# A change to a kernel

A Trainium2 kernel in raw Bass. Each change is traced through the code before it is run; then its result is given, and at the end why.

## The inputs

From the reference program:

~~~python
D_MODEL = 1024
BATCH = 1
SEQ = 256
DEPTH = 2
DEC_BATCH = 8
DEC_SEQ = 8
PAST_LEN = 2048
PAGE_SIZE = 128
MIX_WIDTH = D_MODEL
A_WIDTH = MIX_WIDTH // 2
B_WIDTH = MIX_WIDTH - A_WIDTH
CHUNK_A = 128
A_HEADS = 4
A_HEAD_DIM = A_WIDTH // A_HEADS
B_EXPAND = 128
B_HEADS = B_WIDTH // B_EXPAND
B_DK = B_EXPAND
B_DV = B_WIDTH // B_HEADS
B_QK = B_HEADS * B_DK
CHUNK_B = 64
IN_COLS = 2 * A_WIDTH + 2 * B_QK + 2 * B_WIDTH
SPLITS = [A_WIDTH, 2 * A_WIDTH, 2 * A_WIDTH + B_QK, 2 * A_WIDTH + 2 * B_QK, 2 * A_WIDTH + 2 * B_QK + B_WIDTH]
D_FF = 2816
N_EXPERTS = 8
TOP_K = 2
N_DENSE = (DEPTH + 1) // 2
N_MOE = DEPTH // 2
ALPHA = (2.0 * DEPTH) ** 0.25
BETA = (8.0 * DEPTH) ** -0.25
LN_EPS = 1e-5
RMS_EPS = 1e-6
kernel_name = "hymba_gmlp_hgrn2_deepnorm_adaln_moe_step"
_drawn_inputs = setup_inputs
def setup_inputs(seed: int = 0) -> dict:
    key = jax.random.key(seed)
    ks = jax.random.split(key, 32)
    def nrm(k, shape, scale):
        return jax.random.normal(k, shape, jnp.float32) * scale
    d = D_MODEL
    gate_offset = jnp.concatenate([jnp.zeros((2 * d,), jnp.float32), jnp.ones((d,), jnp.float32),
                                   jnp.zeros((2 * d,), jnp.float32), jnp.ones((d,), jnp.float32)])
    return {
        'x_prompt': nrm(ks[0], (BATCH, SEQ, d), 1.0),
        'x_sample': nrm(ks[1], (DEC_BATCH, DEC_SEQ, d), 1.0),
        'state_hgrn': nrm(ks[2], (DEPTH, DEC_BATCH, B_HEADS, B_DK, B_DV), 0.5),
        'c_prompt': nrm(ks[3], (BATCH, d), 1.0),
        'c_sample': nrm(ks[4], (DEC_BATCH, d), 1.0),
        'w_ada': nrm(ks[5], (DEPTH, d, 6 * d), 0.2 * d ** -0.5),
        'b_ada': nrm(ks[6], (DEPTH, 6 * d), 0.02) + gate_offset,
        'w_in': nrm(ks[7], (DEPTH, d, IN_COLS), d ** -0.5),
        'w_out': nrm(ks[8], (DEPTH, MIX_WIDTH, d), BETA * MIX_WIDTH ** -0.5),
        'a_ln_w': 1.0 + nrm(ks[9], (DEPTH, A_WIDTH), 0.02),
        'a_ln_b': nrm(ks[10], (DEPTH, A_WIDTH), 0.02),
        'a_ws': nrm(ks[11], (DEPTH, A_HEADS, CHUNK_A, CHUNK_A), CHUNK_A ** -0.5),
        'a_bs': 1.0 + nrm(ks[12], (DEPTH, A_HEADS, CHUNK_A), 0.02),
        'lb_logits': nrm(ks[13], (DEPTH, B_QK), 0.5),
        'b_norm_w': 1.0 + nrm(ks[14], (DEPTH, B_DV), 0.02),
        'ln1_w': 1.0 + nrm(ks[15], (DEPTH, d), 0.02),
        'ln1_b': nrm(ks[16], (DEPTH, d), 0.02),
        'ln2_w': 1.0 + nrm(ks[17], (DEPTH, d), 0.02),
        'ln2_b': nrm(ks[18], (DEPTH, d), 0.02),
        'w_ff_gate': nrm(ks[19], (N_DENSE, d, D_FF), d ** -0.5),
        'w_ff_up': nrm(ks[20], (N_DENSE, d, D_FF), d ** -0.5),
        'w_ff_down': nrm(ks[21], (N_DENSE, D_FF, d), BETA * D_FF ** -0.5),
        'w_router': nrm(ks[22], (N_MOE, d, N_EXPERTS), d ** -0.5),
        'e_gate': nrm(ks[23], (N_MOE, N_EXPERTS, d, D_FF), d ** -0.5),
        'e_up': nrm(ks[24], (N_MOE, N_EXPERTS, d, D_FF), d ** -0.5),
        'e_down': nrm(ks[25], (N_MOE, N_EXPERTS, D_FF, d), BETA * D_FF ** -0.5),
    }
def setup_inputs(seed=0):
    import zlib
    import numpy as np
    out = dict(_drawn_inputs(seed))
    spreads = {}
    factors = {'a_ln_w': 8.018, 'a_ln_b': 8.204, 'a_bs': 4.836, 'b_norm_w': 6.038}
    for name, (base, spread) in spreads.items():
        noise = np.random.default_rng([zlib.crc32(name.encode()), seed]).standard_normal(out[name].shape)
        drawn = base * np.exp(spread * noise) if base else spread * noise
        out[name] = __import__('jax').numpy.asarray(drawn.astype(out[name].dtype))
    for name, factor in factors.items():
        out[name] = (out[name] * factor).astype(out[name].dtype)
    return out
~~~

## The kernel

This version passes the check below. Parts that the changes do not touch are left out, as marked.

~~~python
from contextlib import ExitStack
import concourse.bass as bass
from concourse import mybir
ALU = mybir.AluOpType
ACT = mybir.ActivationFunctionType
AX = mybir.AxisListType
F32 = mybir.dt.float32
F32R = mybir.dt.float32r
I32 = mybir.dt.int32
P = 128
class Signal:
    def __init__(self, sem, per=1, base=0):
        self.sem, self.per, self.base = sem, per, base
    def at(self, turn, i=0):
        return turn * self.per + (self.base + i + 1)
def hybrid_trunk(nc, x_prompt, x_sample, state_hgrn, c_prompt, c_sample, w_ada, b_ada, w_in, w_out,
# ... lines 17 to 19 left out
    D = x_prompt.shape[2]
# ... lines 21 to 23 left out
    T = TP + TS
    DEPTH = w_ada.shape[0]
    KD = D // P
    H = a_ws.shape[1]
    AW = H * P
    NE = w_router.shape[2]
    DFF = w_ff_gate.shape[2]
# ... lines 31 to 35 left out
    NT = len(TILES)
    CW = 256
    SLOT = KD * CW
    NFC = DFF // CW
# ... lines 40 to 42 left out
    WIN_ORDER = [6, 7, 4, 5, 8, 9, 2, 3, 0, 1, 10, 11]
# ... lines 44 to 47 left out
    RAW, SPL = 4, 3
# ... lines 49 to 52 left out
    MOE_ORDER = [("gate", 0), ("up", 0)]
# ... lines 54 to 56 left out
    NMC = len(MOE_ORDER)
# ... lines 58 to 66 left out
    for n, key in enumerate(stream):
# ... lines 68 to 72 left out
    NSPLIT = len(split_index)
    SKIP = -NMC % (RAW * SPL)
    assert (NMC + SKIP) % RAW == 0 and NMC % SPL == 0
    MOE_RAW0 = len(stream)
    with ExitStack() as ctx:
        def sb(name, shape, dt=F32, c=ctx):
            return c.enter_context(nc.sbuf_tensor(name, shape, dt))
        def signal(name, per=1, base=0):
            return Signal(ctx.enter_context(nc.semaphore(name)), per, base)
        raw = sb("raw_ring", [P, RAW, SLOT])
        w_hi = sb("w_hi", [P, SPL, SLOT], F32R)
        w_lo = sb("w_lo", [P, SPL, SLOT], F32R)
# ... lines 85 to 87 left out
        ident = sb("ident", [P, P])
        ones = sb("ones", [P, P])
        before = sb("before", [P, P])
# ... lines 91 to 116 left out
            S = sb("S", [P, H, T], c=c1)
# ... lines 118 to 131 left out
        with ExitStack() as c2:
            hf = sb("hf", [P, KD, T], c=c2)
            accT = sb("accT", [P, KD, T], c=c2)
            tok_hi = sb("tok_hi", [P, NT, D], F32R, c=c2)
            tok_lo = sb("tok_lo", [P, NT, D], F32R, c=c2)
            G = sb("G", [P, NT, NE, P], F32R, c=c2)
            GT = sb("GT", [P, NE, T], F32R, c=c2)
            y_hi = sb("y_hi", [P, D], F32R, c=c2)
            y_lo = sb("y_lo", [P, D], F32R, c=c2)
            sil = sb("sil", [P, 2 * T], c=c2)
            aa = sb("aa", [P, 2 * T], c=c2)
# ... lines 143 to 145 left out
            wslot = sb("wslot", [P, NE], c=c2)
            cnt = sb("cnt", [P, 16], c=c2)
            rounds_i = sb("rounds_i", [P, 1], I32, c=c2)
            yf = hf[:, 0:4, :].rearrange("p k t -> p (k t)")[:, 0:D]
            xg_hi, xg_lo = (a[:].rearrange("p k t -> p (k t)")[:, 0:KD * P].rearrange("p (k t) -> p k t", k=KD)
                            for a in (act_hi, act_lo))
            aT_hi, aT_lo = (a[:].rearrange("p k t -> p (k t)")[:, KD * P:KD * P + 2 * P]
# ... lines 153 to 159 left out
        bank = [ctx.enter_context(nc.psum_tensor(f"bank{i}", [P, 512], F32)) for i in range(8)]
# ... lines 161 to 168 left out
        raw_in = [signal(f"raw_in{i}") for i in range(RAW)]
        hi_ready = signal("hi_ready")
        lo_ready = signal("lo_ready")
# ... lines 172 to 245 left out
        GT_mm = signal("GT_mm", NE)
        GT_read = signal("GT_read", NE)
        wsl_mm = signal("wsl_mm")
        wsl_ready = signal("wsl_ready")
        gx_mm = signal("gx_mm", 2)
        xg_hi_ready = signal("xg_hi_ready", 2)
        xg_lo_ready = signal("xg_lo_ready", 2)
        eg_mm = signal("eg_mm", NFC)
        eg_read = signal("eg_read", NFC)
        eu_mm = signal("eu_mm", NFC)
        ea_ready = signal("ea_ready", NFC)
        eT_mm = signal("eT_mm", NFC)
        ea_hi = signal("ea_hi", NFC)
        ea_lo = signal("ea_lo", NFC)
        ed_mm = signal("ed_mm", NFC)
# ... lines 261 to 264 left out
        sc_read = signal("sc_read", KD, base=1)
# ... lines 266 to 283 left out
        def slot_as(buf, s, kind):
            if kind == "down":
                return buf[:, s, :].rearrange("p (j n) -> p j n", n=D)
            return buf[:, s, :].rearrange("p (k n) -> p k n", n=CW)
        def moe_raw(j):
            step = SKIP + j
            s = (MOE_RAW0 + step) % RAW
            use = sum(1 for i in range(j) if (MOE_RAW0 + SKIP + i) % RAW == s)
            per = sum(1 for i in range(NMC) if (MOE_RAW0 + SKIP + i) % RAW == s)
            return s, use, per
        RAW_USES = [sum(1 for n in range(MOE_RAW0) if n % RAW == s) for s in range(RAW)]
        @block.sync
        def _(sp):
# ... lines 297 to 306 left out
            for n, key in enumerate(stream):
                if n >= RAW:
# ... lines 309 to 311 left out
                    else:
                        sp.wait_ge(lo_ready.sem, split_index[old] + 1)
                sp.dma_start(slot_as(raw, n % RAW, key[0]), chunk_source(*key)).then_inc(raw_in[n % RAW].sem, 16)
            sp.wait_ge(rounds_ready.sem, 1)
            rounds = sp.value_load(rounds_i[0:1, 0:1], min_val=1, max_val=NT)
            with sp.Fori(0, rounds) as rd:
                with sp.Fori(0, NE) as e:
                    it = sp.snap(rd * NE + e)
                    for j, (kind, c) in enumerate(MOE_ORDER):
# ... lines 321 to 325 left out
                        sp.wait_ge(lo_ready.sem, it * NMC + (NSPLIT + old + 1))
# ... lines 327 to 329 left out
                        sp.dma_start(slot_as(raw, s, kind), w).then_inc(raw_in[s].sem, 16)
# ... lines 331 to 402 left out
        def loaded(eng, n):
            eng.wait_ge(raw_in[n % RAW].sem, 16 * (n // RAW + 1))
        def chunk_end(key):
            kind, l, c = key
            if kind == "win":
                w = WIN_ORDER.index(c)
                tiles = sum(NT if WIN_ORDER[v] // 2 in (1, 4) else 2 for v in range(w + 1))
                return proj.sem, proj.at(l, tiles - 1)
            if kind == "wout":
                return wo_mm.sem, wo_mm.at(l, 2 * c + 1)
            if kind == "gate":
                return g_mm.sem, g_mm.at(c, 1)
            if kind == "up":
                return u_mm.sem, u_mm.at(c, 1)
            return d_mm.sem, d_mm.at(c, KD - 1)
        def moe_end(j, it):
            kind, c = MOE_ORDER[j]
            s_ = {"gate": eg_mm, "up": eu_mm, "down": ed_mm}[kind]
            return s_.sem, s_.at(it, c)
# ... lines 422 to 427 stand in the diff
        def _(pe):
            def split_mm(out, xh, xl, wh, wl, start, stop, w_moves=False):
                if w_moves:
                    pe.matmul(out, xh, wh, start=start, stop=False)
                    pe.matmul(out, xh, wl, start=False, stop=False)
                    return pe.matmul(out, xl, wh, start=False, stop=stop)
                pe.matmul(out, wh, xh, start=start, stop=False)
                pe.matmul(out, wh, xl, start=False, stop=False)
                return pe.matmul(out, wl, xh, start=False, stop=stop)
            def ada(l, c):
                n = stream.index(("ada", l, c))
                loaded(pe, n)
# ... lines 440 to 445 left out
                w = slot_as(raw, n % RAW, "ada")
# ... lines 447 to 452 left out
            def split_chunk(key):
                i = split_index[key]
                pe.wait_ge(lo_ready.sem, i + 1)
                return [slot_as(b, i % SPL, key[0]) for b in (w_hi, w_lo)]
            n_proj = [0]
            def win(l, w):
                wh, wl = split_chunk(("win", l, WIN_ORDER[w]))
# ... lines 460 to 462 left out
                for m in range(NT if tok else 2):
# ... lines 464 to 466 left out
                    for kk in range(KD):
# ... lines 468 to 471 left out
                        else:
                            cols = slice(m * P, (m + 1) * P)
# ... lines 474 to 518 left out
            for l in range(DEPTH):
# ... lines 520 to 605 left out
                for c in range(NWO):
                    wh, wl = split_chunk(("wout", l, c))
                    for m in range(2):
# ... lines 609 to 611 left out
                        cols = slice(m * P, (m + 1) * P)
# ... lines 613 to 619 left out
                if l == 0:
                    for kind, c in FFN_ORDER:
                        wh, wl = split_chunk((kind, 0, c))
# ... lines 623 to 636 left out
                        done, read, b0 = (g_mm, g_read, 1) if kind == "gate" else (u_mm, a_ready, 3)
                        for m in range(2):
                            if c:
                                pe.wait_ge(read.sem, read.at(c - 1, m))
# ... lines 641 to 644 left out
                            last.then_inc(done.sem, 1)
                    layer_norm(l, 1)
            pe.wait_ge(h_ready.sem, h_ready.at(DEPTH - 1, 3))
            for t, t0, n in VTILES:
                for kk in range(KD):
                    last = pe.matmul(bank[5][0:n, t * NE:(t + 1) * NE], hf[:, kk, t0:t0 + n], w_rt[:, kk, :],
# ... lines 651 to 653 left out
            for t, t0, n in VTILES:
                for half in range(2):
                    if i >= 4:
                        pe.wait_ge(h2_lo.sem, i - 3)
                    for kk in range(4):
                        last = pe.transpose(bank[1 + i % 4][0:n, kk * P:(kk + 1) * P], hf[:, 4 * half + kk, t0:t0 + n],
                                            ident[:])
# ... lines 661 to 663 left out
            for t, t0, n in VTILES:
                for u in range(t):
                    pe.matmul(bank[6][0:n, t * NE:(t + 1) * NE], ones[:, 0:n], sel[:, u, :], start=(u == 0), stop=False)
                pe.matmul(bank[6][0:n, t * NE:(t + 1) * NE], before[0:n, 0:n], sel[0:n, t, :], start=(t == 0), stop=True)
            for t, t0, n in VTILES:
                last = pe.matmul(bank[6][:, NT * NE:(NT + 1) * NE], ones[0:n, :], sel[0:n, t, :],
# ... lines 670 to 672 left out
            pe.wait_ge(rounds_ready.sem, 1)
            rounds = pe.value_load(rounds_i[0:1, 0:1], min_val=1, max_val=NT)
            with pe.Fori(0, rounds) as rd:
                pe.wait_ge(G_ready.sem, G_ready.at(rd))
                for e in range(NE):
                    if e >= 2:
                        pe.wait_ge(GT_read.sem, GT_read.at(rd, e - 2))
                    for t, t0, n in VTILES:
                        last = pe.transpose(bank[3 + e % 2][:, t0:t0 + n], G[0:n, t, e, :].bitcast(F32), ident[0:n, 0:n])
                    last.then_inc(GT_mm.sem, 1)
                for e in range(NE):
                    for t, t0, n in VTILES:
# ... lines 685 to 748 stand in the diff
            for t, t0, n in VTILES:
                for half in range(2):
                    if i >= 4:
                        pe.wait_ge(out_read.sem, i - 3)
                    for kk in range(4):
                        last = pe.transpose(bank[1 + i % 4][0:n, kk * P:(kk + 1) * P], xT[:, 4 * half + kk, t0:t0 + n],
                                            ident[:])
                    last.then_inc(out_T.sem, 1)
                    i += 1
        @block.scalar
        def _(act):
            links = [0]
# ... lines 761 to 764 left out
            done = [0]
            def make_hi(upto):
                while done[0] <= min(upto, NSPLIT - 1):
                    i = done[0]
                    loaded(act, stream.index(split_keys[i]))
                    if i >= SPL:
                        act.wait_ge(*chunk_end(split_keys[i - SPL]))
                    act.activation(w_hi[:, i % SPL, :], raw[:, place[split_keys[i]], :], ACT.Copy).then_inc(hi_ready.sem, 1)
                    done[0] += 1
            def halves(src, ready, ready_at, sig, sig_l, dst):
                for a in range(2):
                    act.wait_ge(ready.sem, ready_at(a))
                    act.activation(dst[:, 4 * a:4 * a + 4, :], src[:, 4 * a:4 * a + 4, :], ACT.Copy).then_inc(sig.sem, 1)
            def layer_norm(l, i):
                act.wait_ge(mean_mm.sem, mean_mm.at(l, i))
                act.activation(nmean[:], bank[7][:, 0:T], ACT.Copy, scale=-1.0 / D).then_inc(mean_ready.sem, 1)
# ... lines 781 to 789 left out
            act.activation(crow[:], crow[:], ACT.Silu).then_inc(crow_silu.sem, 1)
# ... lines 791 to 793 left out
            for l in range(DEPTH):
                halves(hmix, h_ready, lambda a: h_ready.at(l, a), h_hi, l, act_hi)
                base = split_index[("win", l, WIN_ORDER[0])]
                for w in range(NWIN):
# ... lines 798 to 813 left out
                    if w == 1:
                        act.wait_ge(ws_T.sem, ws_T.at(l, 0))
                        act.activation(wsT[:].rearrange("p h t -> p (h t)"), bank[7][:, :], ACT.Copy).then_inc(ws_read.sem, 1)
# ... lines 817 to 832 left out
                for t, t0, n in VTILES:
                    act.wait_ge(kd_T.sem, kd_T.at(l, t))
                    act.activation(kd[0:n, t, :], bank[3 + t][0:n, :], ACT.Copy).then_inc(kd_ready.sem, 1)
                act.wait_ge(sp_mm.sem, sp_mm.at(l, 0))
                act.activation(stp[:].rearrange("p h v -> p (h v)"), bank[6][:, :], ACT.Copy).then_inc(sp_ready.sem, 1)
                act.wait_ge(mx_read.sem, mx_read.at(l, 2))
                act.activation(act_hi[:, 0:H, :], ug[:, 0:H, :], ACT.Copy).then_inc(mix_hi.sem, 1)
                for h in range(H):
                    act.wait_ge(o_mm.sem, o_mm.at(l, h))
                    act.activation(Z[:, h, :], bank[1 + h % 2][:, 0:T], ACT.Copy)
# ... lines 843 to 847 left out
                act.activation(act_hi[:, H:2 * H, :], ug[:, H:2 * H, :], ACT.Copy).then_inc(mix_hi.sem, 1)
# ... lines 849 to 852 left out
                if l == 0:
                    at = {key: split_index[(key[0], 0, key[1])] for key in FFN_ORDER}
                    for c in range(NFC):
                        make_hi(at[("gate", c)] + 2)
                        for m in range(2):
# ... lines 858 to 860 left out
                            act.activation(sil[:, m * T:(m + 1) * T], bank[1 + m][:, 0:T], ACT.Silu).then_inc(g_read.sem, 1)
                        make_hi(at[("up", c)] + 2)
                        act.wait_ge(a_ready.sem, a_ready.at(c, 1))
                        if c:
                            act.wait_ge(d_mm.sem, d_mm.at(c - 1, KD - 1))
                        act.activation(dT_hi.rearrange("p j t -> p (j t)"), aa[:, :], ACT.Copy).then_inc(a_hi.sem, 1)
                    make_hi(at[("down", NFC - 1)] + 2)
                    layer_norm(l, 1)
            act.wait_ge(rt_sub.sem, 1)
            act.activation(lg[:, 1], lg[:, 1], ACT.Exp).then_inc(rt_exp.sem, 1)
            for i, (t, half) in enumerate((t, half) for t in range(NT) for half in range(2)):
                n = TILES[t][1]
                act.wait_ge(h2_T.sem, i + 1)
# ... lines 874 to 922 stand in the diff
                act.wait_ge(out_T.sem, i + 1)
                act.activation(xtok[0:n, t, 512 * half:512 * half + 512], bank[1 + i % 4][0:n, :], ACT.Copy).then_inc(out_read.sem, 1)
        @block.vector
        def _(dve):
            links = [0]
            def link(ins):
                links[0] += 1
                ins.then_inc(dve_link.sem, 1)
                dve.wait_ge(dve_link.sem, links[0])
            done = [0]
            def make_lo(upto):
                while done[0] <= min(upto, NSPLIT - 1):
                    i = done[0]
                    dve.wait_ge(hi_ready.sem, i + 1)
                    dve.tensor_tensor(w_lo[:, i % SPL, :], raw[:, place[split_keys[i]], :],
                                      w_hi[:, i % SPL, :].bitcast(F32), ALU.subtract).then_inc(lo_ready.sem, 1)
                    done[0] += 1
# ... lines 940 to 943 left out
            def modulate(l, i, out):
                sh, sc = 3 * KD * i, 3 * KD * i + KD
                for a in range(2):
                    ks = slice(4 * a, 4 * a + 4)
                    link(dve.tensor_tensor(samples(out[:, ks, TP:T]), samples(xT[:, ks, TP:T]), per_seq(sc + 4 * a, 4), ALU.mult))
                    dve.tensor_tensor(samples(out[:, ks, TP:T]), samples(out[:, ks, TP:T]), per_seq(sh + 4 * a, 4), ALU.add)
                    for kk in range(4 * a, 4 * a + 4):
                        last = dve.tensor_scalar(out[:, kk, 0:TP], xT[:, kk, 0:TP], modT[:, sc + kk, 0:1],
                                                 modT[:, sh + kk, 0:1], ALU.mult, ALU.add)
                    last.then_inc(h_ready.sem, 1)
                for a in range(2):
                    ks = slice(4 * a, 4 * a + 4)
                    dve.wait_ge(h_hi.sem, h_hi.at(l, 2 * i + a))
                    dve.tensor_tensor(act_lo[:, ks, :], out[:, ks, :], act_hi[:, ks, :].bitcast(F32),
                                      ALU.subtract).then_inc(h_lo.sem, 1)
                link(dve.tensor_scalar(xT[:], xT[:], ALPHA, None, ALU.mult))
            def layer_norm(l, i):
                nm = nmean[:].unsqueeze(1).to_broadcast([P, KD, T])
                dve.wait_ge(mean_ready.sem, mean_ready.at(l, i))
                dve.tensor_tensor(xT[:], xT[:], nm, ALU.add).then_inc(zc_ready.sem, 1)
# ... lines 964 to 972 left out
            def modulation(l, part):
                a, b = (0, 2 * KD) if part == 0 else (2 * KD, NM)
                dve.wait_ge(ada_used.sem, ada_index[("ada", l, (b * P) // CW - 1)] + 1)
# ... lines 976 to 981 left out
            def add_channels(l):
# ... lines 983 to 986 left out
                dve.tensor_tensor(xT[:, :, TP:T], xT[:, :, TP:T], hf[:, :, TP:T], ALU.add).then_inc(z_ready.sem, 1)
# ... lines 988 to 1011 left out
            for l in range(DEPTH):
# ... lines 1013 to 1016 left out
                for w in range(NWIN):
                    make_lo(min(base + w + 2, base + NWIN - 1))
                    if w == 2:
# ... lines 1020 to 1024 left out
                        dve.tensor_scalar(k[:], fe[:], -1.0, 1.0, ALU.mult, ALU.add).then_inc(fg_ready.sem, 1)
# ... lines 1026 to 1032 left out
                    if w == 4:
                        dve.wait_ge(ws_T.sem, ws_T.at(l, 1))
                        dve.tensor_tensor(wsS[:], bank[7][0:TS, 0:H * TS].rearrange("p (h t) -> p h t", h=H),
                                          same_seq[:].unsqueeze(1).to_broadcast([TS, H, TS]), ALU.mult).then_inc(ws_read.sem, 1)
                    def blocks(ap, n, hb):
                        return ap[:, :, 0:n].rearrange("p h (b j) -> p h b j", j=2 * hb)
                    if w >= 4 and w - 4 < NL - 1:
# ... lines 1040 to 1047 left out
                        dve.tensor_tensor(d4[:, :, :, hb:2 * hb], b4[:, :, :, hb:2 * hb], mid, ALU.subtract).then_inc(D_ready.sem, 1)
# ... lines 1049 to 1054 left out
                        dve.tensor_tensor(z4[:, :, :, hb:2 * hb], e4[:, :, :, hb:2 * hb], blocks(q, n, hb)[:, :, :, hb:2 * hb],
                                          ALU.mult).then_inc(Z_ready.sem, 1)
# ... lines 1057 to 1098 left out
                dve.tensor_tensor(k[:], k[:], D_[:], ALU.mult).then_inc(qk_ready.sem, 1)
                for t, t0, n in VTILES:
                    dve.wait_ge(mx_mm.sem, mx_mm.at(l, t))
                    dve.tensor_tensor(ug[:, 0:H, t0:t0 + n], ug[:, 0:H, t0:t0 + n],
                                      bank[6 + t % 2][:, 0:H * n].rearrange("p (h t) -> p h t", h=H), ALU.mult).then_inc(mx_read.sem, 1)
                if l == 0:
                    modulation(0, 1)
                for h in range(H):
# ... lines 1107 to 1109 left out
                    dve.tensor_tensor(iexp, itok[0:TS, 2, hs].unsqueeze(1).to_broadcast([TS, NB, P]),
                                      in_seq[:].unsqueeze(2).to_broadcast([TS, NB, P]), ALU.mult).then_inc(ix_ready.sem, 1)
                    if h == 0:
                        dve.wait_ge(mix_hi.sem, mix_hi.at(l, 0))
                        dve.tensor_tensor(act_lo[:, 0:H, :], ug[:, 0:H, :], act_hi[:, 0:H, :].bitcast(F32),
                                          ALU.subtract).then_inc(mix_lo.sem, 1)
# ... lines 1116 to 1133 left out
                dve.tensor_tensor(act_lo[:, H:2 * H, :], ug[:, H:2 * H, :], act_hi[:, H:2 * H, :].bitcast(F32),
                                  ALU.subtract).then_inc(mix_lo.sem, 1)
# ... lines 1136 to 1142 left out
                for m in range(KD):
# ... lines 1144 to 1148 left out
                    dve.tensor_tensor(tmp.rearrange("p (b s) -> p b s", s=DS), b[:, TP:T].rearrange("p (b s) -> p b s", s=DS),
                                      modT[:, gt + m, 1:NC].unsqueeze(2).to_broadcast([P, NB, DS]), ALU.mult).then_inc(wo_read.sem, 1)
# ... lines 1151 to 1157 left out
                if l == 0:
                    at = {key: split_index[(key[0], 0, key[1])] for key in FFN_ORDER}
                    def gather_down(c):
                        make_lo(at[("down", c)] + 2)
                        for m in range(KD):
# ... lines 1163 to 1165 left out
                            if c == 0:
                                dve.tensor_copy(accT[:, m, :], b).then_inc(d_read.sem, 1)
                            else:
                                dve.wait_ge(d_read.sem, i - KD + 1)
                                dve.tensor_tensor(accT[:, m, :], accT[:, m, :], b, ALU.add).then_inc(d_read.sem, 1)
                    for c in range(NFC):
# ... lines 1172 to 1174 left out
                        for m in range(2):
# ... lines 1176 to 1179 left out
                            dve.tensor_tensor(aa[:, m * T:(m + 1) * T], sil[:, m * T:(m + 1) * T], bank[3 + m][:, 0:T],
                                              ALU.mult).then_inc(a_ready.sem, 1)
                        dve.wait_ge(a_hi.sem, a_hi.at(c))
                        dve.tensor_tensor(dT_lo.rearrange("p j t -> p (j t)"), aa[:, :],
                                          dT_hi.rearrange("p j t -> p (j t)").bitcast(F32), ALU.subtract).then_inc(a_lo.sem, 1)
                    gather_down(NFC - 1)
                    dve.wait_ge(d_read.sem, KD * NFC)
# ... lines 1187 to 1196 left out
            dve.tensor_tensor(lg[:, 1], lg[:, 0], over_e(0), ALU.subtract).then_inc(rt_sub.sem, 1)
            for i, (t, half) in enumerate((t, half) for t in range(NT) for half in range(2)):
                n = TILES[t][1]
                cols = slice(512 * half, 512 * half + 512)
                dve.wait_ge(h2_hi.sem, i + 1)
                dve.tensor_tensor(tok_lo[0:n, t, cols], bank[1 + i % 4][0:n, :], tok_hi[0:n, t, cols].bitcast(F32),
                                  ALU.subtract).then_inc(h2_lo.sem, 1)
# ... lines 1204 to 1206 left out
            link(dve.tensor_tensor(lg[:, 1], lg[:, 1], over_e(2), ALU.mult))
            for t in range(NT):
                mine = lg[:, 1, t, :].unsqueeze(2).to_broadcast([P, NE, NE])
                other = lg[:, 1, t, :].unsqueeze(1).to_broadcast([P, NE, NE])
                dve.tensor_tensor(cmp[:, 0, t], other, mine, ALU.is_gt)
                link(dve.tensor_tensor(cmp[:, 1, t], other, mine, ALU.is_equal))
                link(dve.tensor_tensor(cmp[:, 1, t], cmp[:, 1, t], lower_e[:], ALU.mult))
                link(dve.tensor_tensor(cmp[:, 0, t], cmp[:, 0, t], cmp[:, 1, t], ALU.add))
                link(dve.tensor_reduce(lg[:, 2, t, :], cmp[:, 0, t], AX.X, ALU.add))
            dve.tensor_scalar(sel, lg[:, 2], TOP_K - 0.5, None, ALU.is_lt).then_inc(sel_ready.sem, 1)
            dve.wait_ge(sel_ready.sem, 1)
            link(dve.tensor_tensor(lg[:, 4], lg[:, 1], sel, ALU.mult))
            link(dve.tensor_reduce(red[:, 3, :], lg[:, 4], AX.X, ALU.add))
            link(dve.reciprocal(red[:, 4, :], red[:, 3, :]))
            link(dve.tensor_tensor(comb, lg[:, 4], over_e(4), ALU.mult))
            dve.wait_ge(pos_mm.sem, 1)
            link(dve.tensor_copy(cnt[:, 0:NE], bank[6][:, NT * NE:(NT + 1) * NE]))
            link(dve.tensor_reduce(cnt[:, 8:9], cnt[:, 0:NE], AX.X, ALU.max))
            link(dve.tensor_scalar(cnt[:, 9:10], cnt[:, 8:9], P + 0.5, 1.0, ALU.is_gt, ALU.add))
            link(dve.tensor_scalar(cnt[:, 10:11], cnt[:, 8:9], 2 * P + 0.5, None, ALU.is_gt))
            link(dve.tensor_tensor(cnt[:, 11:12], cnt[:, 9:10], cnt[:, 10:11], ALU.add))
            dve.tensor_copy(rounds_i[:], cnt[:, 11:12]).then_inc(rounds_ready.sem, 1)
            for t, t0, n in VTILES:
                last = dve.scalar_tensor_tensor(posm[0:n, t, :], bank[6][0:n, t * NE:(t + 1) * NE], 1.0, sel[0:n, t, :],
                                                ALU.add, ALU.mult)
            link(last)
            for t, t0, n in VTILES:
                last = dve.tensor_scalar(posm[0:n, t, :], posm[0:n, t, :], -1.0, None, ALU.add)
            link(last)
            dve.memset(accT[:], 0.0).then_inc(sc_read.sem, 1)
            dve.wait_ge(rounds_ready.sem, 1)
            rounds = dve.value_load(rounds_i[0:1, 0:1], min_val=1, max_val=NT)
            with dve.Fori(0, rounds) as rd:
                dve.wait_ge(sc_read.sem, rd * (NE * KD) + 1)
                for e in range(NE):
                    for t, t0, n in VTILES:
                        last = dve.tensor_scalar(G[0:n, t, e, :], col_iota[0:n, :], posm[0:n, t, e:e + 1], None, ALU.is_equal)
                last.then_inc(G_ready.sem, 1)
                dve.wait_ge(G_ready.sem, G_ready.at(rd))
                for t, t0, n in VTILES:
# ... lines 1247 to 1299 stand in the diff
_INS = ['x_prompt', 'x_sample', 'state_hgrn', 'c_prompt', 'c_sample', 'w_ada', 'b_ada', 'w_in', 'w_out', 'a_ln_w', 'a_ln_b',
        'a_ws', 'a_bs', 'lb_logits', 'b_norm_w', 'ln1_w', 'ln1_b', 'ln2_w', 'ln2_b', 'w_ff_gate', 'w_ff_up', 'w_ff_down',
        'w_router', 'e_gate', 'e_up', 'e_down']
_OUTS = [((1, 256, 1024), 'float32'), ((8, 8, 1024), 'float32'), ((2, 1, 4, 128, 128), 'float32'),
         ((2, 8, 4, 128, 128), 'float32'), ((2, 1, 128, 512), 'float32'), ((2, 8, 8, 512), 'float32')]
def kernel(**inputs):
    import numpy as _np
    import concourse.bacc as _bacc
    from concourse import mybir as _mybir
    from concourse.bass_utils import run_bass_kernel_spmd as _run
    nc = _bacc.Bacc("TRN2", target_bir_lowering=False, num_devices=1)
    arrays, args = {}, []
    for name in _INS:
        a = _np.ascontiguousarray(inputs[name])
        arrays[f"in_{name}_dram"] = a
        args.append(nc.dram_tensor(f"in_{name}_dram", a.shape, _mybir.dt.from_np(a.dtype), kind="ExternalInput").ap())
    for i, (shape, dtype) in enumerate(_OUTS):
        dt = _mybir.dt.from_np(_np.dtype(dtype))
        args.append(nc.dram_tensor(f"out_{i}_dram", shape, dt, kind="ExternalOutput").ap())
# ... lines 1319 to 1321 left out
~~~

## The check

Each version is built for the chip and then run in the instruction-level simulator with its race detector on. The run must end, and the outputs must be finite and agree with the reference within bounds. A version can fail by a data race, a semaphore race, a deadlock, NaN or inf, wrong values, a read of memory that it has not written, or a refusal by the build. The simulator fills memory that was never written with NaN and refuses most reads of bytes that still belong to an earlier tile.

## Change 1, to the kernel above

~~~diff
--- before.py
+++ after.py
@@ -422,6 +422,7 @@
         split_keys = [key for key in stream if key[0] != "ada"]
         sel, comb, posm = lg[:, 3], lg[:, 5], lg[:, 6]
         TOP_K = 2
+        GX_BANKS, SC_BANKS = (0, 4), (7, 2, 0, 4)
         NROWS, NFIRST = 7 * DEPTH + 5, 2 * NT + 1
         VTILES = [(0, 0, P), (1, P, P), (2, TP, TS)]
         @block.tensor
@@ -685,64 +686,84 @@
                         last = pe.matmul(bank[5][:, e:e + 1], G[0:n, t, e, :].bitcast(F32), comb[0:n, t, e:e + 1],
                                          start=(t == 0), stop=(t == NT - 1))
                 last.then_inc(wsl_mm.sem, 1)
-                with pe.Fori(0, NE) as e:
-                    it = pe.snap(rd * NE + e)
-                    def weights(j):
-                        pe.wait_ge(lo_ready.sem, it * NMC + (NSPLIT + j + 1))
-                        return [slot_as(b, (NSPLIT + j) % SPL, MOE_ORDER[j][0]) for b in (w_hi, w_lo)]
-                    pe.wait_ge(sc_read.sem, it * KD + 1)
+                def turn(it, c):
+                    pe.wait_ge(ea_ready.sem, ea_ready.at(it, c))
+                    if c:
+                        pe.wait_ge(ea_lo.sem, ea_lo.at(it, c - 1))
+                    for j in range(2):
+                        last = pe.transpose(bank[7][:, j * P:(j + 1) * P],
+                                            aa[:, c % 2 * CW + j * P:c % 2 * CW + (j + 1) * P], ident[:])
+                    last.then_inc(eT_mm.sem, 1)
+                def gather(e):
+                    slots = slice(e, e + 1) if isinstance(e, int) else bass.ds(e, 1)
                     for half in range(2):
                         for kk in range(4):
                             f0 = (4 * half + kk) * P
-                            out = bank[(7, 0)[half]][:, kk * P:(kk + 1) * P]
+                            out = bank[GX_BANKS[half]][:, kk * P:(kk + 1) * P]
                             for i, part in enumerate((tok_hi, tok_lo)):
                                 for t, t0, n in VTILES:
                                     last = pe.matmul(out, part[0:n, t, f0:f0 + P],
-                                                     G[0:n, t, bass.ds(e, 1), :].rearrange("p o s -> p (o s)"),
+                                                     G[0:n, t, slots, :].rearrange("p o s -> p (o s)"),
                                                      start=(i == 0 and t == 0), stop=(i == 1 and t == NT - 1))
                         last.then_inc(gx_mm.sem, 1)
-                    def turn(c):
-                        pe.wait_ge(ea_ready.sem, ea_ready.at(it, c))
-                        if c:
-                            pe.wait_ge(ea_lo.sem, ea_lo.at(it, c - 1))
-                        for j in range(2):
-                            last = pe.transpose(bank[7][:, j * P:(j + 1) * P],
-                                                aa[:, c % 2 * CW + j * P:c % 2 * CW + (j + 1) * P], ident[:])
-                        last.then_inc(eT_mm.sem, 1)
-                    for j, (kind, c) in enumerate(MOE_ORDER):
-                        if kind == "down":
-                            if c == NFC - 1:
-                                turn(c)
-                            wh, wl = weights(j)
-                            pe.wait_ge(ea_lo.sem, ea_lo.at(it, c))
-                            for i in range(2):
-                                for half in range(2):
-                                    cols = slice(512 * half, 512 * half + 512)
-                                    last = split_mm(bank[5 + half][:, :], aT_hi[:, i, :], aT_lo[:, i, :],
-                                                    wh[:, i, cols], wl[:, i, cols], c == 0 and i == 0,
-                                                    c == NFC - 1 and i == 1, w_moves=True)
-                            last.then_inc(ed_mm.sem, 1)
-                            continue
+                def chunk(it, j):
+                    kind, c = MOE_ORDER[j]
+                    pe.wait_ge(lo_ready.sem, it * NMC + (NSPLIT + j + 1))
+                    wh, wl = [slot_as(b, (NSPLIT + j) % SPL, kind) for b in (w_hi, w_lo)]
+                    if kind == "down":
+                        pe.wait_ge(ea_lo.sem, ea_lo.at(it, c))
+                        for i in range(2):
+                            for half in range(2):
+                                cols = slice(512 * half, 512 * half + 512)
+                                last = split_mm(bank[5 + half][:, :], aT_hi[:, i, :], aT_lo[:, i, :],
+                                                wh[:, i, cols], wl[:, i, cols], c == 0 and i == 0,
+                                                c == NFC - 1 and i == 1, w_moves=True)
+                        last.then_inc(ed_mm.sem, 1)
+                        return
+                    done, read, b0 = (eg_mm, eg_read, 1) if kind == "gate" else (eu_mm, ea_ready, 3)
+                    if j == 0:
+                        pe.wait_ge(xg_lo_ready.sem, xg_lo_ready.at(it, 1))
+                    if (kind, c) == ("gate", 1):
+                        pe.wait_ge(sc_read.sem, it * KD + 1)
+                    if c >= 2:
+                        pe.wait_ge(read.sem, read.at(it, c - 2))
+                    for kk in range(KD):
+                        last = split_mm(bank[b0 + c % 2][:, 0:CW], xg_hi[:, kk, :], xg_lo[:, kk, :],
+                                        wh[:, kk, :], wl[:, kk, :], kk == 0, kk == KD - 1, w_moves=True)
+                    last.then_inc(done.sem, 1)
+                def rest_of(it, following):
+                    for j in range(1, NMC):
+                        kind, c = MOE_ORDER[j]
                         if kind == "up" and c:
-                            turn(c - 1)
-                        wh, wl = weights(j)
-                        done, read, b0 = (eg_mm, eg_read, 1) if kind == "gate" else (eu_mm, ea_ready, 3)
-                        if j == 0:
-                            pe.wait_ge(xg_lo_ready.sem, xg_lo_ready.at(it, 1))
-                        if c >= 2:
-                            pe.wait_ge(read.sem, read.at(it, c - 2))
-                        for kk in range(KD):
-                            last = split_mm(bank[b0 + c % 2][:, 0:CW], xg_hi[:, kk, :], xg_lo[:, kk, :],
-                                            wh[:, kk, :], wl[:, kk, :], kk == 0, kk == KD - 1, w_moves=True)
-                        last.then_inc(done.sem, 1)
+                            turn(it, c - 1)
+                        if j == NMC - 1:
+                            turn(it, c)
+                            if following is not None:
+                                gather(following)
+                        chunk(it, j)
+                def scatter(it, e):
+                    slots = slice(e, e + 1) if isinstance(e, int) else bass.ds(e, 1)
+                    to_tok = GT[:, slots, :].rearrange("p o t -> p (o t)")
                     for m in range(KD):
                         pe.wait_ge(yw_lo.sem, yw_lo.at(it, m // 4))
-                        if m >= 2:
-                            pe.wait_ge(sc_read.sem, sc_read.at(it, m - 2))
-                        out = bank[(7, 0)[m % 2]][:, 0:T]
-                        to_tok = GT[:, bass.ds(e, 1), :].rearrange("p o t -> p (o t)")
+                        if m >= 4:
+                            pe.wait_ge(sc_read.sem, sc_read.at(it, m - 4))
+                        out = bank[SC_BANKS[m % 4]][:, 0:T]
                         pe.matmul(out, y_hi[:, m * P:(m + 1) * P], to_tok, start=True, stop=False)
                         pe.matmul(out, y_lo[:, m * P:(m + 1) * P], to_tok, start=False, stop=True).then_inc(sc_mm.sem, 1)
+                first = pe.snap(rd * NE)
+                pe.wait_ge(GT_read.sem, GT_read.at(rd, NE - 1))
+                gather(0)
+                chunk(first, 0)
+                with pe.Fori(0, NE - 1) as e:
+                    it = pe.snap(rd * NE + e)
+                    following = pe.snap(rd * NE + e + 1)
+                    rest_of(it, pe.snap(e + 1))
+                    chunk(following, 0)
+                    scatter(it, e)
+                it = pe.snap(rd * NE + (NE - 1))
+                rest_of(it, None)
+                scatter(it, NE - 1)
             layer_norm(DEPTH - 1, 1)
             pe.wait_ge(x_ready.sem, x_ready.at(DEPTH - 1, 1))
             i = 0
@@ -874,49 +895,66 @@
                 act.activation(tok_hi[0:n, t, 512 * half:512 * half + 512], bank[1 + i % 4][0:n, :], ACT.Copy).then_inc(h2_hi.sem, 1)
             act.wait_ge(rounds_ready.sem, 1)
             rounds = act.value_load(rounds_i[0:1, 0:1], min_val=1, max_val=NT)
+            at_e = {key: j for j, key in enumerate(MOE_ORDER)}
             with act.Fori(0, rounds) as rd:
                 for e in range(NE):
                     act.wait_ge(GT_mm.sem, GT_mm.at(rd, e))
                     act.activation(GT[:, e, :], bank[3 + e % 2][:, 0:T], ACT.Copy).then_inc(GT_read.sem, 1)
-                with act.Fori(0, NE) as e:
-                    it = act.snap(rd * NE + e)
-                    act.wait_ge(sc_read.sem, it * KD + 1)
-                    done_e = [0]
-                    def expert_hi(upto):
-                        while done_e[0] <= min(upto, NMC - 1):
-                            j = done_e[0]
-                            s, use, per = moe_raw(j)
-                            act.wait_ge(raw_in[s].sem, it * (16 * per) + 16 * (RAW_USES[s] + use + 1))
-                            if j >= SPL:
-                                act.wait_ge(*moe_end(j - SPL, it))
-                            act.activation(w_hi[:, (NSPLIT + j) % SPL, :], raw[:, s, :], ACT.Copy).then_inc(hi_ready.sem, 1)
-                            done_e[0] += 1
-                    at = {key: j for j, key in enumerate(MOE_ORDER)}
-                    expert_hi(1)
+                def expert_hi(it, first, upto, wrap=False):
+                    for j in range(first, upto + 1):
+                        s, use, per = moe_raw(j)
+                        act.wait_ge(raw_in[s].sem, it * (16 * per) + 16 * (RAW_USES[s] + use + 1))
+                        if j >= SPL:
+                            act.wait_ge(*moe_end(j - SPL, it))
+                        elif wrap is not None:
+                            act.wait_ge(*moe_end(NMC + j - SPL, wrap))
+                        act.activation(w_hi[:, (NSPLIT + j) % SPL, :], raw[:, s, :], ACT.Copy).then_inc(hi_ready.sem, 1)
+                def tokens(it):
                     for half in range(2):
                         act.wait_ge(gx_mm.sem, gx_mm.at(it, half))
                         act.activation(xg_hi[:, 4 * half:4 * half + 4, :].rearrange("p k s -> p (k s)"),
-                                       bank[(7, 0)[half]][:, :], ACT.Copy).then_inc(xg_hi_ready.sem, 1)
-                    def silu(c):
-                        expert_hi(at[("gate", c)] + 2)
-                        act.wait_ge(eg_mm.sem, eg_mm.at(it, c))
-                        if c >= 2:
-                            act.wait_ge(ea_ready.sem, ea_ready.at(it, c - 2))
-                        act.activation(sil[:, c % 2 * CW:(c % 2 + 1) * CW], bank[1 + c % 2][:, 0:CW], ACT.Silu).then_inc(eg_read.sem, 1)
-                    silu(0)
-                    for c in range(NFC):
-                        if c + 1 < NFC:
-                            silu(c + 1)
+                                       bank[GX_BANKS[half]][:, :], ACT.Copy).then_inc(xg_hi_ready.sem, 1)
+                def silu(it, c):
+                    act.wait_ge(eg_mm.sem, eg_mm.at(it, c))
+                    if c >= 2:
+                        act.wait_ge(ea_ready.sem, ea_ready.at(it, c - 2))
+                    act.activation(sil[:, c % 2 * CW:(c % 2 + 1) * CW], bank[1 + c % 2][:, 0:CW], ACT.Silu).then_inc(eg_read.sem, 1)
+                def turned(it, c):
+                    act.wait_ge(eT_mm.sem, eT_mm.at(it, c))
+                    if c:
+                        act.wait_ge(ed_mm.sem, ed_mm.at(it, c - 1))
+                    act.activation(aT_hi.rearrange("p j s -> p (j s)"), bank[7][:, 0:CW], ACT.Copy).then_inc(ea_hi.sem, 1)
+                def expert(it, following):
+                    silu(it, 0)
+                    done_e = SPL
+                    for c in range(NFC - 1):
+                        upto = min(at_e[("gate", c + 1)] + 2, NMC - 1)
+                        expert_hi(it, done_e, upto)
+                        done_e = upto + 1
+                        silu(it, c + 1)
                         if c == NFC - 2:
-                            expert_hi(NMC - 1)
-                        act.wait_ge(eT_mm.sem, eT_mm.at(it, c))
-                        if c:
-                            act.wait_ge(ed_mm.sem, ed_mm.at(it, c - 1))
-                        act.activation(aT_hi.rearrange("p j s -> p (j s)"), bank[7][:, 0:CW], ACT.Copy).then_inc(ea_hi.sem, 1)
+                            expert_hi(it, done_e, NMC - 1)
+                        turned(it, c)
+                    if following is not None:
+                        expert_hi(following, 0, 0, wrap=it)
+                    turned(it, NFC - 1)
+                    if following is not None:
+                        expert_hi(following, 1, 1, wrap=it)
+                        tokens(following)
                     for half in range(2):
                         act.wait_ge(y_read.sem, y_read.at(it, half))
                         act.activation(y_hi[:, 512 * half:512 * half + 512], yf[:, 512 * half:512 * half + 512],
                                        ACT.Copy).then_inc(yw_hi.sem, 1)
+                    if following is not None:
+                        expert_hi(following, 2, 2, wrap=it)
+                first = act.snap(rd * NE)
+                act.wait_ge(sc_read.sem, first * KD)
+                expert_hi(first, 0, SPL - 1, wrap=None)
+                tokens(first)
+                with act.Fori(0, NE - 1) as e:
+                    it = act.snap(rd * NE + e)
+                    expert(it, act.snap(rd * NE + e + 1))
+                expert(act.snap(rd * NE + (NE - 1)), None)
             layer_norm(DEPTH - 1, 1)
             for i, (t, half) in enumerate((t, half) for t in range(NT) for half in range(2)):
                 n = TILES[t][1]
@@ -1247,53 +1285,70 @@
                     last = dve.tensor_scalar(posm[0:n, t, :], posm[0:n, t, :], -float(P), None, ALU.add)
                 dve.wait_ge(wsl_mm.sem, wsl_mm.at(rd))
                 dve.tensor_copy(wslot[:], bank[5][:, 0:NE]).then_inc(wsl_ready.sem, 1)
-                with dve.Fori(0, NE) as e:
-                    it = dve.snap(rd * NE + e)
-                    done_e = [0]
-                    def expert_lo(upto):
-                        while done_e[0] <= min(upto, NMC - 1):
-                            j = done_e[0]
-                            s = moe_raw(j)[0]
-                            dve.wait_ge(hi_ready.sem, it * NMC + (NSPLIT + j + 1))
-                            dve.tensor_tensor(w_lo[:, (NSPLIT + j) % SPL, :], raw[:, s, :],
-                                              w_hi[:, (NSPLIT + j) % SPL, :].bitcast(F32), ALU.subtract).then_inc(lo_ready.sem, 1)
-                            done_e[0] += 1
-                    at_e = {key: j for j, key in enumerate(MOE_ORDER)}
-                    dve.wait_ge(sc_read.sem, it * KD + 1)
-                    expert_lo(1)
+                def expert_lo(it, first, upto):
+                    for j in range(first, upto + 1):
+                        s = moe_raw(j)[0]
+                        dve.wait_ge(hi_ready.sem, it * NMC + (NSPLIT + j + 1))
+                        dve.tensor_tensor(w_lo[:, (NSPLIT + j) % SPL, :], raw[:, s, :],
+                                          w_hi[:, (NSPLIT + j) % SPL, :].bitcast(F32), ALU.subtract).then_inc(lo_ready.sem, 1)
+                def tokens(it):
                     for half in range(2):
                         dve.wait_ge(xg_hi_ready.sem, xg_hi_ready.at(it, half))
                         ks = slice(4 * half, 4 * half + 4)
-                        dve.tensor_tensor(xg_lo[:, ks, :].rearrange("p k s -> p (k s)"), bank[(7, 0)[half]][:, :],
+                        dve.tensor_tensor(xg_lo[:, ks, :].rearrange("p k s -> p (k s)"), bank[GX_BANKS[half]][:, :],
                                           xg_hi[:, ks, :].rearrange("p k s -> p (k s)").bitcast(F32),
                                           ALU.subtract).then_inc(xg_lo_ready.sem, 1)
-                    def gated(c):
-                        expert_lo(at_e[("up", c)] + 2)
-                        dve.wait_ge(eu_mm.sem, eu_mm.at(it, c))
-                        dve.wait_ge(eg_read.sem, eg_read.at(it, c))
-                        if c >= 2:
-                            dve.wait_ge(eT_mm.sem, eT_mm.at(it, c - 2))
-                        cs = slice(c % 2 * CW, (c % 2 + 1) * CW)
-                        dve.tensor_tensor(aa[:, cs], sil[:, cs], bank[3 + c % 2][:, 0:CW], ALU.mult).then_inc(ea_ready.sem, 1)
-                    gated(0)
-                    for c in range(NFC):
-                        dve.wait_ge(ea_hi.sem, ea_hi.at(it, c))
-                        dve.tensor_tensor(aT_lo.rearrange("p j s -> p (j s)"), bank[7][:, 0:CW],
-                                          aT_hi.rearrange("p j s -> p (j s)").bitcast(F32), ALU.subtract).then_inc(ea_lo.sem, 1)
-                        if c + 1 < NFC:
-                            gated(c + 1)
-                    dve.wait_ge(wsl_ready.sem, wsl_ready.at(rd))
+                def gated(it, c):
+                    dve.wait_ge(eu_mm.sem, eu_mm.at(it, c))
+                    dve.wait_ge(eg_read.sem, eg_read.at(it, c))
+                    if c >= 2:
+                        dve.wait_ge(eT_mm.sem, eT_mm.at(it, c - 2))
+                    cs = slice(c % 2 * CW, (c % 2 + 1) * CW)
+                    dve.tensor_tensor(aa[:, cs], sil[:, cs], bank[3 + c % 2][:, 0:CW], ALU.mult).then_inc(ea_ready.sem, 1)
+                def turned(it, c):
+                    dve.wait_ge(ea_hi.sem, ea_hi.at(it, c))
+                    dve.tensor_tensor(aT_lo.rearrange("p j s -> p (j s)"), bank[7][:, 0:CW],
+                                      aT_hi.rearrange("p j s -> p (j s)").bitcast(F32), ALU.subtract).then_inc(ea_lo.sem, 1)
+                def expert(it, following):
+                    gated(it, 0)
+                    for c in range(NFC - 1):
+                        expert_lo(it, 3 * c + 3, 3 * c + 4)
+                        turned(it, c)
+                        expert_lo(it, 3 * c + 5, min(3 * c + 5, NMC - 1))
+                        gated(it, c + 1)
+                    if following is not None:
+                        expert_lo(following, 0, 0)
+                    turned(it, NFC - 1)
+                    if following is not None:
+                        expert_lo(following, 1, 1)
+                        tokens(following)
                     dve.wait_ge(ed_mm.sem, ed_mm.at(it, NFC - 1))
+                def add_up(it, e, following):
+                    col = slice(e, e + 1) if isinstance(e, int) else bass.ds(e, 1)
                     for half in range(2):
-                        dve.tensor_scalar(yf[:, 512 * half:512 * half + 512], bank[5 + half][:, :], wslot[:, bass.ds(e, 1)],
+                        dve.tensor_scalar(yf[:, 512 * half:512 * half + 512], bank[5 + half][:, :], wslot[:, col],
                                           None, ALU.mult).then_inc(y_read.sem, 1)
                     for half in range(2):
                         cols = slice(512 * half, 512 * half + 512)
                         dve.wait_ge(yw_hi.sem, yw_hi.at(it, half))
                         dve.tensor_tensor(y_lo[:, cols], yf[:, cols], y_hi[:, cols].bitcast(F32), ALU.subtract).then_inc(yw_lo.sem, 1)
+                    if following is not None:
+                        expert_lo(following, 2, 2)
                     for m in range(KD):
                         dve.wait_ge(sc_mm.sem, sc_mm.at(it, m))
-                        dve.tensor_tensor(accT[:, m, :], accT[:, m, :], bank[(7, 0)[m % 2]][:, 0:T], ALU.add).then_inc(sc_read.sem, 1)
+                        dve.tensor_tensor(accT[:, m, :], accT[:, m, :], bank[SC_BANKS[m % 4]][:, 0:T], ALU.add).then_inc(sc_read.sem, 1)
+                first = dve.snap(rd * NE)
+                expert_lo(first, 0, SPL - 1)
+                dve.wait_ge(wsl_ready.sem, wsl_ready.at(rd))
+                tokens(first)
+                with dve.Fori(0, NE - 1) as e:
+                    it = dve.snap(rd * NE + e)
+                    following = dve.snap(rd * NE + e + 1)
+                    expert(it, following)
+                    add_up(it, e, following)
+                it = dve.snap(rd * NE + (NE - 1))
+                expert(it, None)
+                add_up(it, NE - 1, None)
             dve.wait_ge(sc_read.sem, rounds * (NE * KD) + 1)
             add_channels(DEPTH - 1)
             layer_norm(DEPTH - 1, 1)
~~~

### Trace

1. The diff, in order.
 - Constants: `GX_BANKS = (0, 4)` and `SC_BANKS = (7, 2, 0, 4)` replace the bank pair (7, 0).
 - PE: `gather`, `chunk`, `rest_of`, `scatter`. The next expert's gather and gate 0 move ahead of the current scatter. The loop runs `NE - 1` trips and the last expert is peeled. A wait on `GT_read` is added, and the wait on `sc_read` moves.
 - ACT: `expert_hi` takes a range and `wrap`. The next expert's splits 0, 1, 2 and its `tokens` move into the current expert. The start wait on `sc_read` leaves the expert loop.
 - DVE: the same shift for `expert_lo` and `tokens`; `add_up` reads `SC_BANKS`.

2. Numbers. NFC = 2816/256 = 11. MOE_ORDER's tail is left out, but `turn(c - 1)` before up c, and down c needing `ea_lo` c, fit gate c, up c, down c-1. So gate c = 3c-1 for c >= 1, up c = 3c, down c = 3c+4, last down 10 = 32, NMC = 33. This agrees with `NMC % SPL == 0` and gives SKIP = 3.

3. Is every chunk split once, in order? ACT: 0..2 before the expert, c=0 does 3..4, c=1 does 5..7, c=9 does 29..31 then 32. DVE: c=0 does 3,4,5; c=1 does 6,7,8; c=9 does 30,31 and `min(32, 32)`. Both add 0, 1, 2 of `following`. The counts `it * NMC + NSPLIT + j + 1` therefore still name the same chunk.

4. Are weight slots overwritten early? Slots go by j % 3 from NSPLIT, so next 0, 1, 2 replace 30, 31, 32. `act.wait_ge(*moe_end(NMC + j - SPL, wrap))` waits for up 10, down 9 and down 10 respectively. DVE writes `w_lo` after `hi_ready`, hence after the same matmuls. Closed. With `wrap=None`, round 0 follows `rounds_ready`, which DVE raises after `pos_mm`, issued by PE after its last wout matmul. The Trainium skill's TensorE page says matmuls complete in program order. Later rounds follow `GT_mm`, raised after `G_ready`, which DVE raises after `sc_read >= rd*64 + 1`.

5. `act.wait_ge(sc_read.sem, first * KD)` is one short of the old wait. Does that admit an early write? At rd=1 it is 64, where the full count is 65. The preceding `GT_mm` wait already carries the full 65, as step 4 showed. At rd=0 it is zero, and `GT_mm` again follows DVE's memset. Harmless.

6. Raw ring. Slot is (base + 3 + j) % 4, so next j=0 takes j=32's slot. SP's wait is partly left out; its visible count is unchanged. Does the new order starve it? DVE does lo 32 before `gated(it, 10)` and before `expert_lo(following, 0, 0)`, so SP can load next 0 before either engine needs it. Next 1 to 3 reuse 29 to 31, already split.

7. Deadlock in a middle trip, c=1. ACT hi 5 waits gate 1, hi 6 up 1, hi 7 down 0. Down 0 needs lo 4 and `ea_lo` 0, both done by DVE in c=0. ACT `silu` 2 needs gate 2 (j=5), lo 5 being done before `gated(1)`. `turned(1)` needs `turn(1)`, which needs `ea_ready` 1 and `ea_lo` 0. No cycle.

8. Deadlock at the seam. PE: up 10, down 9, turn 10, gather(f), down 10, gate 0 of f, scatter. ACT: hi f0 (up 10), turned 10, hi f1 (down 9), tokens f, y_hi, hi f2 (down 10). DVE: gated 10, lo f0, turned 10, lo f1, tokens f, wait down 10, y, lo f2, accumulate. Turn 10 needs gated 10; gather needs nothing from later lines; gate 0 needs lo f0 and xg_lo, both before DVE's down 10 wait; scatter needs `yw_lo`, raised before lo f2. Each wait points to earlier work. The next trip has up 0 with lo 1, then gate 1 with `sc_read >= it*KD + 1`, which `add_up` completes.

9. PSUM.
 - gather(f) on bank 0: in every trip but a round's first, last read by scatter it-1, closed by the `sc_read` wait at gate 1; in the first trip last read by `tokens(first)`, closed by `xg_lo_ready` in gate 0. Bank 4: up 9, read by `gated(9)`, closed by `ea_ready` in turn 9.
 - gate 0 of f on bank 1 has no `eg_read` wait. The last reader is `silu` 10; DVE waits `eg_read` 10 before `ea_ready` 10, which turn 10 awaits. Up 0 on bank 3: last reader `gated(10)`, same line.
 - scatter: bank 7's readers end with `ea_lo` 10, awaited at down 10; bank 2's `silu` 9 precedes `ea_ready` 9; banks 0 and 4 are read by both tokens halves, closed by `xg_lo_ready.at(it, 1)` in gate 0 of f. m=4 to 7 wait for `sc_read` of m-4.
 - gate 1 writes bank 2, turn 0 bank 7 and up 1 bank 4, all after the full `sc_read`.
 - down 0 on banks 5 and 6: scatter waited `yw_lo`, after `y_read`. In a round's first expert bank 5's `wslot` copy precedes DVE's `tokens(first)`.
 - round start: `GT_read.at(rd, NE - 1)` clears banks 3 and 4; `G_ready` clears the scatter banks.

10. SBUF without the old ACT barrier.
 - `xg_hi`: readers end at up 10, awaited by hi f0. `xg_lo`: DVE awaited `eu_mm` 10 in `gated(10)`.
 - `sil` half 0: `silu(f, 0)` has no `ea_ready` wait. `eg_mm` of f0 follows turn 10 on PE, which awaited `ea_ready` 10. Half 1, read by `gated(9)`, closes the same way.
 - `aa`: DVE passed `ea_hi` 10, raised after `eT_mm` 10.
 - `aT_hi`: `turned(f, 0)` skips `ed_mm`, but hi f2 awaited down 10, which PE issued after `ea_lo` 10.
 - `y_hi`: ACT awaits `y_read` of f, raised after DVE awaited all eight `sc_mm` of the prior expert. `yf` and `y_lo` are covered by `yw_hi` and `sc_mm`.

11. Operands. Matmul outputs are 512 or T = 320 fp32 columns, within a bank. Each DVE instruction has at most one PSUM input. Static slices and `bass.ds` both keep three dims for the rearrange. Indices e+1 run 1 to 7. GpSimd gets no new work. `wslot` is written and `wsl_ready` awaited before use. Each named semaphore keeps one raising engine.

12. Weighing. No fault stands. The riskiest new access is gate 0 of the next expert and the scatter sharing banks freed by other engines; `xg_lo_ready.at(it, 1)` and turn 10's `ea_ready` wait close it. The second is `aT_hi` at `turned(f, 0)`, closed by `wrap` on chunk 2. Some doubt stays over the unprinted SP wait and register use of the added snaps. The forecast is a pass.

Verdict before the run: it passes the check (chance of passing: 86 in 100).

### Result

The version passed the check.

## Why change 1 passed

A near version failed with a data race:

~~~text
PsumBankConflict: PSUM bank conflict (core 0): PE WRITE(bank4) and the earlier Activation READ(bank4) both use PSUM bank 4, partitions 0-31, and nothing orders them: the earlier instruction is Activation instruction #256 and engine PE is only synchronized with Activation instructions through #254.
Prior Instruction I-8483 : ACT Activation wait:S[GT_mm]>=R[Activation_tmp_8480] out=[dt.float32r@GT_set+2240:[[2560, 128], [1, 320]]] in=[dt.float32@bank4_set:[[512, 128], [1, 320]], 0, 1, 0] func=ActivationFunctionType.Copy  update:S[GT_read]++1
[cut]
~~~

From that version to this one:

~~~diff
--- before.py
+++ after.py
@@ -753,4 +753,5 @@
                         pe.matmul(out, y_lo[:, m * P:(m + 1) * P], to_tok, start=False, stop=True).then_inc(sc_mm.sem, 1)
                 first = pe.snap(rd * NE)
+                pe.wait_ge(GT_read.sem, GT_read.at(rd, NE - 1))
                 gather(0)
                 chunk(first, 0)
@@ -1339,6 +1340,6 @@
                 first = dve.snap(rd * NE)
                 expert_lo(first, 0, SPL - 1)
+                dve.wait_ge(wsl_ready.sem, wsl_ready.at(rd))
                 tokens(first)
-                dve.wait_ge(wsl_ready.sem, wsl_ready.at(rd))
                 with dve.Fori(0, NE - 1) as e:
                     it = dve.snap(rd * NE + e)
~~~

The place where this could most easily have broken is the start of a round. `GX_BANKS = (0, 4)` puts the second half of `gather(0)` on bank 4, and the GT transposes use `bank[3 + e % 2]`, so e = 7 uses bank 4 too. The rule, from the message, is that two engines must be ordered on a shared PSUM bank. The Trainium skill's PSUM page says the same per bank and 32-partition quadrant.

Within the transposes PE waits only for `GT_read.at(rd, e - 2)`, so it knows of copies through e = 5. The near version's message shows this: the ACT copy writes `GT_set+2240`, and 2240 / 320 = 7. It is instruction #256, while PE is synchronized through #254. The line `pe.wait_ge(GT_read.sem, GT_read.at(rd, NE - 1))` before `gather(0)` closes that gap.

In the older kernel the gather used banks 7 and 0. Bank 4 was next written by up 1, after gate 0's `xg_lo_ready` wait. DVE raises that signal after `xg_hi_ready`, which ACT raises behind its GT copies in its own queue.

At the seams, the waits of turns 9 and 10 on `ea_ready`, of down 10 on `ea_lo`, of gate 0 on `xg_lo_ready` and of gate 1 on `sc_read` free the shared banks between them.

The other edit, moving the `wsl_ready` wait, is not named by the message; its effect alone was not run.

The trace in hindsight. The forecast was right. Step 9 decided it: "`GT_read.at(rd, NE - 1)` clears banks 3 and 4" is the line whose absence fails the near version. The recount holds: NMC 33, SKIP 3, T 320, 65 for the full `sc_read` count, and slots 30, 31 and 32 replaced by the next 0, 1 and 2. One detail is false without effect: step 11 gives matmul outputs as 512 or 320 columns, but gate and up write 256 (`CW`) and each gather matmul writes 128, which also fit a bank. Step 12 put the main risk at the seam, while the near version broke at the start of a round. Step 2 inferred MOE_ORDER's unprinted tail; the printed DVE bounds `3 * c + 3` to `3 * c + 5` agree with it. Step 6 rested on SP's partly unprinted wait. The pass settles that wait and the added snaps for the simulator only; the chip was not run.

To carry over. When a prefetched write moves to another PSUM bank, find that bank's last reader on every path in, including the start of the loop, and check that a wait covers that last reader and not only an earlier one two trips back.
